# A change to a kernel

A Trainium2 kernel in Tile. Each change is traced through the code before it is run; then its result is given, and at the end why.

## The inputs

From the reference program:

~~~python
D_MODEL = 1024
BATCH = 1
SEQ = 512
DEPTH = 1
ROPE_THETA = 500000.0
NORM_EPS = 1e-6
BLOCK_Q = 128
MLA_HEADS = 8
MLA_NOPE_DIM = 64
MLA_ROPE_DIM = 32
MLA_QK_DIM = MLA_NOPE_DIM + MLA_ROPE_DIM
MLA_V_DIM = 64
MLA_Q_RANK = 384
MLA_KV_RANK = 256
MLA_WIDTH = MLA_HEADS * MLA_V_DIM
DIFF_HEADS = 4
DIFF_HEAD_DIM = 64
DIFF_V_DIM = 2 * DIFF_HEAD_DIM
DIFF_ROT_DIM = DIFF_HEAD_DIM // 4
DIFF_QK_WIDTH = DIFF_HEADS * 2 * DIFF_HEAD_DIM
DIFF_WIDTH = DIFF_HEADS * DIFF_V_DIM
N_BRANCHES = 2
IN_SIZES = (MLA_Q_RANK, MLA_KV_RANK, MLA_ROPE_DIM, DIFF_QK_WIDTH, DIFF_QK_WIDTH, DIFF_WIDTH, N_BRANCHES * D_MODEL)
IN_WIDTH = MLA_Q_RANK + MLA_KV_RANK + MLA_ROPE_DIM + 2 * DIFF_QK_WIDTH + DIFF_WIDTH + N_BRANCHES * D_MODEL
FFN_HIDDEN = ((-(-8 * D_MODEL // 3) + 255) // 256) * 256
CHUNK = 64
Q_BLOCK = 128
HEAD_DIM = 64
FOX_HEADS = 8
DSA_HEADS = 8
IDX_HEADS = 8
IDX_DIM = 32
TOPK_MAX = 256
ROPE_FRACTION = 4
D_FF = 2816
N_SUBLAYERS = 3
FOX_WIDTH = FOX_HEADS * HEAD_DIM
def setup_inputs(seed=0):
    out = dict(first_inputs(seed))
    for name, value in second_inputs(seed + 1).items():
        if name != "x":
            out[name + "_2"] = value
    return out
def setup_inputs(seed=0):
    import zlib
    import numpy as np
    out = dict(_drawn_inputs(seed))
    spreads = {}
    factors = {'norm_mix_g': 3.104,
     'b_gate': 3.25,
     'mla_q_norm_g': 8.0,
     'mla_kv_norm_g': 8.0,
     'diff_lambda_k1': 8.0,
     'diff_lambda_q2': 8.0,
     'diff_subln_g': 6.659,
     'norm_ffn_g': 4.01,
     'norm_final_g': 2.887,
     'ada_b_2': 3.695,
     'norm_g_2': 4.34,
     'fox_f_bias_2': 64.0,
     'fox_qk_g_2': 8.0,
     'dsa_qk_g_2': 8.0}
    for name, (base, spread) in spreads.items():
        noise = np.random.default_rng([zlib.crc32(name.encode()), seed]).standard_normal(out[name].shape)
        drawn = base * np.exp(spread * noise) if base else spread * noise
        out[name] = jnp.asarray(drawn.astype(out[name].dtype))
    for name, factor in factors.items():
        out[name] = (out[name] * factor).astype(out[name].dtype)
    return out
~~~

## The kernel

This version passes the check below. Parts that the changes do not touch are left out, as marked.

~~~python
import logging
import math
from contextlib import ExitStack
import numpy as np
import concourse.bass as bass
import concourse.tile as tile
from concourse import mybir
from concourse._compat import with_exitstack
F32 = mybir.dt.float32
F32R = mybir.dt.float32r
I32 = mybir.dt.int32
AF = mybir.ActivationFunctionType
OP = mybir.AluOpType
AX = mybir.AxisListType
P = 128
S = 512
NT = S // P
D = 1024
KD = D // P
FF = 2816
KF = FF // P
EPS = 1e-6
BIG = 1.0e30
CHUNK = 64
TOPK = 128
WST, WHL = 3, 3
HEAD, TAIL = 3, 3
LAT1, LAT2 = 1600.0, 3900.0
_VROWS = [("b_gate", 16), ("mla_q_norm_g", 3), ("mla_kv_norm_g", 2),
          ("diff_subln_g", 1), ("norm_ffn_g", 8), ("norm_final_g", 8), ("norm_g_2", 24), ("c_2", 8)]
_VOFF = {}
# ... lines 32 to 35 left out
_VFOX = _o
_VN = _o + 2
# ... lines 38 to 43 left out
C_TRI, C_CAU, C_CHK, C_ONE, C_FR = 0, 128, 640, 768, 896
C_FOX = C_FR + NF1 + NF2
C_SEL = C_FOX + 18
C_N = C_SEL + P
# ... lines 48 to 66 left out
def tile_two_blocks(ctx: ExitStack, tc: tile.TileContext, A: dict, out: bass.AP, dbg=None, stop=None):
    nc = tc.nc
    PE, ACT, DVE, POOL, SP = nc.tensor, nc.scalar, nc.vector, nc.gpsimd, nc.sync
    PSUM = bass.MemoryType.PSUM
    dbg = dbg or {}
    def bc(ap, shape):
        return ap.to_broadcast(shape)
    def flat(name):
        ap = A[name]
        n = 1
        for s in ap.shape:
            n *= s
        return ap.tensor, ap.offset, n
    def rows(name, n0=0, n=None):
        t, o, tot = flat(name)
        n = tot // P if n is None else n
        return bass.AP(tensor=t, offset=o + n0 * P, ap=[[P, n], [1, P]])
    def bcast_rows(name, off, n):
        t, o, _ = flat(name)
        return bass.AP(tensor=t, offset=o + off, ap=[[0, P], [1, n]])
    def dump(name, ap):
        if name in dbg:
            SP.dma_start(dbg[name], ap)
    def mark(n):
        if "marks" in dbg:
            dbg["marks"].append((n, int(nc.get_next_instruction_name().split("-")[1])))
    const = ctx.enter_context(tc.tile_pool(name="const", bufs=1))
    xp = ctx.enter_context(tc.tile_pool(name="xp", bufs=1))
    hp = ctx.enter_context(tc.tile_pool(name="hp", bufs=1))
    wp = ctx.enter_context(tc.tile_pool(name="wp", bufs=1))
    tp = ctx.enter_context(tc.tile_pool(name="tp", bufs=1))
    pp = ctx.enter_context(tc.tile_pool(name="pp", bufs=1, space=PSUM))
    def psd():
        return pp.tile([P, 512], F32, name="psd", tag="d", bufs=4)
    def pst():
        return pp.tile([P, 512], F32, name="pst", tag="tr", bufs=1)
    def pss():
        return pp.tile([P, 512], F32, name="pss", tag="s", bufs=2)
    def pso():
        return pp.tile([P, 512], F32, name="pso", tag="o", bufs=1)
    HALVES = ((0, 256), (256, 512))
    WHOLE = ((0, 512),)
    w_in = A["w_in"][0]
    w_in2 = A["w_in_2"][0]
    ctx.enter_context(tc.manual_schedule(engines={mybir.EngineType.PE}))
    clock = [0.0]
    agenda = []
    def pe(ns):
        clock[0] += ns
        while agenda and agenda[0][0] <= clock[0]:
            agenda.pop(0)[1]()
    def later(ns, f):
        agenda.append((clock[0] + ns, f))
        agenda.sort(key=lambda a: a[0])
    def flush():
        while agenda:
            agenda.pop(0)[1]()
    p0 = ExitStack()
    pre = p0.enter_context(tc.tile_pool(name="pre", bufs=1))
    ident = const.tile([P, P], F32, name="ident")
    SP.dma_start(ident, A["ident"])
    vm = pre.tile([8, P], F32, name="vm")
    ACT.dma_start(vm, rows("norm_mix_g"))
    xN = pre.tile([P, NT, D], F32, name="xN")
# ... lines 131 to 133 left out
    CC = const.tile([P, C_N], F32, name="CC")
    POOL.dma_start(CC, A["consts"])
    dsag = const.tile([P, 2, 64], F32, name="dsag")
    POOL.dma_start(dsag.rearrange("p a b -> p (a b)"), bcast_rows("dsa_qk_g_2", 0, 128))
    foxb = const.tile([P, 8], F32, name="foxb")
# ... lines 139 to 141 left out
    chk = CC[:, C_CHK:C_CHK + P]
    def causal(t):
        return CC[:, C_CAU + 384 - P * t:C_CAU + 512]
    def parts(pool, n, tag, rows_=P, cols_=S):
        return [(pool.tile([rows_, cols_], F32R, name=f"{tag}h{k}", tag=f"{tag}h{k}"),
                 pool.tile([rows_, cols_], F32R, name=f"{tag}l{k}", tag=f"{tag}l{k}")) for k in range(n)]
    mark("setup")
    gm = const.tile([P, 8], F32, name="gm")
    ps = pst()
# ... lines 151 to 167 left out
    def rsqrt_of(v, n):
        nt_ = tp.tile([P, 3, n], F32, name="nt_", tag=f"nt{n}", bufs=2)
        y, u, nv = nt_[:, 0], nt_[:, 1], nt_[:, 2]
        DVE.tensor_scalar(u.bitcast(I32), v.bitcast(I32), 1, None, op0=OP.logical_shift_right)
        DVE.tensor_scalar(y.bitcast(I32), u.bitcast(I32), -1.0, float(0x5f3759df), op0=OP.mult, op1=OP.add)
        DVE.tensor_scalar(nv, v, -0.5, None, op0=OP.mult)
        for _ in range(3):
            DVE.tensor_tensor(u, y, y, op=OP.mult)
            DVE.tensor_tensor(u, u, nv, op=OP.mult)
            DVE.scalar_tensor_tensor(y, u, 1.5, y, op0=OP.add, op1=OP.mult)
        return y
    def rstd_of(ssum, n, width):
        v = tp.tile([P, n], F32, name="v_", tag=f"v{n}", bufs=2)
        DVE.tensor_scalar(v, ssum, 1.0 / width, EPS, op0=OP.mult, op1=OP.add)
        return rsqrt_of(v, n)
    def load_w(W, r0, nk, c0, ncol, eng=None):
        st = wp.tile([P, 1024], F32, name="wst", tag="wst", bufs=WST)
# ... lines 185 to 190 left out
        hi = wp.tile([P, 1024], F32R, name="whi", tag="whi", bufs=WHL)
        lo = wp.tile([P, 1024], F32R, name="wlo", tag="wlo", bufs=WHL)
# ... lines 193 to 196 left out
    def split(kt, m):
        r, k0 = [], 0
        while k0 < kt:
            n = min(m, kt - k0)
            r.append((k0, n))
            k0 += n
        return r
    def col_pieces(W, kt, c0, eng=None):
        n = -(-kt // 8)
        per = -(-kt // n)
        r = []
        for k0, n_ in split(kt, per):
            hi, lo = load_w(W, k0 * P, n_, c0, P, eng)
            r += [(hi[:, k], lo[:, k]) for k in range(n_)]
        return r
    def mm3(ps, a, b, first, last):
        PE.matmul(ps, a[0], b[0], start=first, stop=False)
        PE.matmul(ps, a[0], b[1], start=False, stop=False)
        PE.matmul(ps, a[1], b[0], start=False, stop=last)
    def sl(a, s):
        return a[0][:, s], a[1][:, s]
    def gemm_T(items, acts, kt):
        for W, c0, ev in items:
            ws = col_pieces(W, kt, c0)
            ps = psd()
            for k in range(kt):
                mm3(ps, ws[k], acts[k], k == 0, k == kt - 1)
                if k == kt - 1:
                    ev(ps, 0, S)
                pe(648)
                yield 648
    def gemm_T_halves(items, acts, kt, after=None, k_outer=False):
        ws = [col_pieces(W, kt, c0, POOL if k_outer else None) for W, c0, _ in items]
        for a, b in HALVES:
# ... lines 231 to 246 left out
            if after:
                after(a, b)
    def gemm_N(*a):
        run(gemm_Ng(*a))
    def gemm_Ng(W, c0, ncol, acts, kt, evac):
        pq = [psd() for _ in range(NT)]
        for k0, nk in split(kt, 1024 // ncol):
            hi, lo = load_w(W, k0 * P, nk, c0, ncol)
            for t in range(NT):
                for k in range(nk):
                    mm3(pq[t][:, :ncol], sl(acts[k0 + k], slice(t * P, (t + 1) * P)), (hi[:, k], lo[:, k]),
                        k0 + k == 0, k0 + k == kt - 1)
                    if k0 + k == kt - 1:
                        evac(pq[t][:, :ncol], t)
                    ns = 3 * max(107.0, ncol / 2.4)
                    pe(ns)
                    yield ns
    def run(g):
        for _ in g:
            pass
    def weave(main, fill):
        debt = 0.0
        for want in main:
            debt += want
            while debt > 0:
                n = next(fill, None)
                if n is None:
                    break
                debt -= n
        run(fill)
    def chain(*gs):
        for g in gs:
            if callable(g):
                g()
            else:
                yield from g
    def bcast_tok(r, cols):
        ps = pss()
        for i, c in enumerate(cols):
            PE.transpose(ps[:, i * P:(i + 1) * P], r[:, c:c + 1].to_broadcast([P, P]), ident)
        return ps
    class Stat:
        def __init__(self, name):
            self.acc = tp.tile([P, S], F32, name="acc" + name, tag="acc" + name, bufs=1)
            self.seen = set()
        def add(self, x, a, b, scale=1.0):
            for a, b, o in ([(a, b, 0)] if b - a <= 256 else [(a, a + 256, 0), (a + 256, b, 256)]):
                xx = x[:, o:o + b - a]
                if a not in self.seen:
                    ACT.activation(self.acc[:, a:b], xx, AF.Square, scale=scale)
                    self.seen.add(a)
                else:
                    sq = tp.tile([P, b - a], F32, name="sq", tag="sq", bufs=2)
                    ACT.activation(sq, xx, AF.Square, scale=scale)
                    DVE.tensor_tensor(self.acc[:, a:b], self.acc[:, a:b], sq, op=OP.add)
        def sums(self, a, b, ps, c0):
            for i in range((b - a) // P):
                s = a + i * P
                PE.matmul(ps[:, c0 + i:c0 + i + 1], self.acc[:, s:s + P], ones[:, 0:1],
                          start=True, stop=True)
    def norm_half(x, R, a, b, g, sh, acts):
        for k in range(KD):
            xn = tp.tile([P, b - a], F32, name="xn", tag="xn", bufs=2)
            hi, lo = acts[k]
            DVE.scalar_tensor_tensor(xn, x[k][:, a:b], g(k), R, op0=OP.mult, op1=OP.mult)
            if sh is None:
                ACT.activation(hi[:, a:b], xn, AF.Copy)
                DVE.tensor_tensor(lo[:, a:b], xn, hi[:, a:b].bitcast(F32), op=OP.subtract)
            else:
                ACT.activation(hi[:, a:b], xn, AF.Identity, bias=sh(k))
                DVE.scalar_tensor_tensor(lo[:, a:b], xn, sh(k), hi[:, a:b].bitcast(F32),
                                         op0=OP.add, op1=OP.subtract)
    def norm_T(x, stat, g, sh):
        acts = parts(hp, KD, "h")
        def half(a, b):
            def first():
                pv = pst()
                stat.sums(a, b, pv, 0)
                r = rstd_of(pv[:, 0:2], 2, D)
                later(LAT2, lambda: second(r))
            def second(r):
                R = bcast_tok(r, (0, 1))
                norm_half(x, R[:, :b - a], a, b, g, sh, acts)
            later(LAT1, first)
        return acts, half
    def apply_rope(ap, x, H, o, half, tab):
# ... lines 333 to 337 left out
        tt = [ap.tile([P, 512], F32, name="rp", tag="sc", bufs=3)[:, :n].rearrange(
            "p (t h i) -> p t h i", t=NT, h=H) for _ in range(3)]
        DVE.tensor_tensor(tt[0], x1, cb, op=OP.mult)
        DVE.tensor_tensor(tt[1], x2, sb, op=OP.mult)
        DVE.tensor_tensor(tt[2], x1, sb, op=OP.mult)
        DVE.tensor_tensor(x1, tt[0], tt[1], op=OP.subtract)
        DVE.tensor_tensor(x2, x2, cb, op=OP.mult)
        DVE.tensor_tensor(x2, x2, tt[2], op=OP.add)
    def turn(src, rows_, hi, lo, scale=None, bank=psd):
        ps = bank()
        for t in range(NT):
            PE.transpose(ps[:rows_, t * P:(t + 1) * P], src(t), ident)
        if scale is None:
            ACT.activation(hi, ps[:rows_], AF.Copy)
            DVE.tensor_tensor(lo, ps[:rows_], hi.bitcast(F32), op=OP.subtract)
        else:
            ACT.activation(hi, ps[:rows_], AF.Copy, scale=scale)
            DVE.scalar_tensor_tensor(lo, ps[:rows_], scale, hi.bitcast(F32), op0=OP.mult, op1=OP.subtract)
    def head_parts(pool, src, rows_, nm, scale=None, bank=psd):
        hi = pool.tile([P, S], F32R, name=nm + "h", tag=nm + "h", bufs=2)
        lo = pool.tile([P, S], F32R, name=nm + "l", tag=nm + "l", bufs=2)
        turn(src, rows_, hi[:rows_], lo[:rows_], scale, bank)
        return hi, lo
    def attention(ap, maps, fill):
        n = len(maps) * NT
        qk, st, ex_late, exs = {}, {}, [], {}
        def prep(m):
            if m < len(maps):
                p = maps[m]["prep"]
                qk[m] = p() if p else qk[m - 1]
                if maps[m]["extra"]:
                    ex_late.append((m, maps[m]["extra"]))
        def scores(i):
            m, t = divmod(i, NT)
            M = maps[m]
            q, k = qk[m]
            w = P * (t + 1)
            qs = slice(t * P, (t + 1) * P)
            st[i] = [one_map(M, m, t, q, k, w, qs, *r) for r in zip(M["rows"], M["sums"])]
            if "pair" in M:
                M["pair"](t, *(sc[:, :w] for sc in st[i]))
            st[i] = st[i][0]
        def one_map(M, m, t, q, k, w, qs, rows, sums):
            r0, r1 = rows
            ps = pss()
            PE.matmul(ps[:, :w], q[0][r0:r1, qs], k[0][r0:r1, :w], start=True, stop=False)
# ... lines 384 to 392 left out
            sc = ap.tile([P, S], F32, name="sc", tag="sc", bufs=3)
            mn = ap.tile([P, 1], F32, name="mn", tag="mn", bufs=4)
            DVE.tensor_tensor_reduce(sc[:, :w], ps[:, :w], M["mask"](t), scale=1.0, scalar=3.0e38,
                                     op0=OP.add, op1=OP.min, accum_out=mn)
            ACT.activation(sc[:, :w], sc[:, :w], AF.Exp, bias=mn, scale=-1.0,
                           accum_out=sums[:, t:t + 1])
            return sc
        def turned(i):
            t = i % NT
            w = P * (t + 1)
            pt = pst()
            for j in range(t + 1):
                PE.transpose(pt[:, j * P:(j + 1) * P], st[i][:, j * P:(j + 1) * P], ident)
            pe(107.0 * (t + 1))
            pT = ap.tile([P, S], F32, name="pT", tag="pT", bufs=2)
            (ACT.copy if t % 2 else DVE.tensor_copy)(pT[:, :w], pt[:, :w])
            st[i] = pT
        po = {}
        def values(i):
            m, t = divmod(i, NT)
            M = maps[m]
            if t == 0:
                po[m] = pso()
            pT = st.pop(i)
            for j in range(t + 1):
                PE.matmul(M["po"](po[m], t), pT[:, j * P:(j + 1) * P], M["V"](j), start=j == 0, stop=j == t)
            pe(213.0 * (t + 1))
            if t == NT - 1:
                M["done"](po.pop(m))
        prep(0)
        for i in range(n + 2):
            if i < n:
                scores(i)
            yield fill * 0.5
            if 0 <= i - 1 < n:
                turned(i - 1)
            if i % NT == 1 and i < n:
                prep(i // NT + 1)
            yield fill * 0.25
            if 0 <= i - 2 < n:
                values(i - 2)
            yield fill * 0.25
    MOD = const.tile([P, 72], F32, name="MOD")
    ada = A["ada_w_2"][0]
    ada_state = {"i": 0}
    def ada_group(fp):
# ... lines 439 to 442 left out
        acc = fp.tile([P, 512], F32, name="ada", tag="ada", bufs=2)
        for q in range(4):
            st = wp.tile([P, 1024], F32, name="wst", tag="wst", bufs=WST)
            v = st.rearrange("p (k c) -> p k c", k=2)
            SP.dma_start(v, ada[q * 256:q * 256 + 256, i * 512:i * 512 + 512].rearrange("(k p) c -> p k c", p=P))
            for k in range(2):
                kc = cond[:, 2 * q + k:2 * q + k + 1]
                if q + k == 0:
                    DVE.tensor_scalar(acc, v[:, k], kc, None, op0=OP.mult)
                else:
                    DVE.scalar_tensor_tensor(acc, v[:, k], kc, acc, op0=OP.mult, op1=OP.add)
        v = fp.tile([P, 512], F32, name="ada", tag="ada", bufs=2)
        DVE.transpose(v, acc)
        g = i % 6
        if g == 0:
            ada_state["sums"] = fp.tile([P, 96], F32, name="ada_red", tag="ada_red", bufs=2)
        ada_red = ada_state["sums"]
        DVE.tensor_reduce(ada_red[:, 16 * g:16 * g + 16], v.rearrange("p (c j) -> p c j", j=32), axis=AX.X, op=OP.add)
        def columns():
            s = i // 6
            ps = pso()
            PE.matmul(ps[:, :96], CC[:, C_SEL:C_SEL + P], ada_red, start=True, stop=True)
            for q in range(4):
                r = slice(32 * q, 32 * q + 32)
                DVE.tensor_tensor(MOD[r, 24 * s:24 * s + 24],
                                  ps[r, :96].rearrange("p (c q) -> p c q", q=4)[:, :, q],
                                  VC[r, 128 + 24 * s:128 + 24 * s + 24], op=OP.add)
            mods(s)
        if g == 5:
            later(9000, columns)
    def ffn(x, acts, w1, w3, w2, gate, stat_add, after, tick=None):
        with tc.tile_pool(name="ffn", bufs=1, reuse_waits="tile") as fp:
            hid = parts(fp, KF, "f")
            sil = {}
            def ev_gate(m):
                def ev(ps, a, b):
                    if a == 0:
                        sil[m] = fp.tile([P, S], F32, name="sil", tag="sil", bufs=2)
                    ACT.activation(sil[m][:, a:b], ps, AF.Silu)
                return ev
            def ev_up(m):
                def ev(ps, a, b):
                    hf = fp.tile([P, b - a], F32, name="hf", tag="hf", bufs=2)
                    DVE.tensor_tensor(hf, ps, sil[m][:, a:b], op=OP.mult)
                    hi, lo = hid[m]
                    ACT.activation(hi[:, a:b], hf, AF.Copy)
                    DVE.tensor_tensor(lo[:, a:b], hf, hi[:, a:b].bitcast(F32), op=OP.subtract)
                return ev
# ... lines 491 to 498 left out
            def ev_down(m):
                def ev(ps, a, b):
                    if gate is None:
                        DVE.tensor_tensor(x[m][:, a:b], ps, x[m][:, a:b], op=OP.add)
                    else:
                        DVE.scalar_tensor_tensor(x[m][:, a:b], ps, gate(m), x[m][:, a:b],
                                                 op0=OP.mult, op1=OP.add)
                    stat_add(m, a, b)
                return ev
# ... lines 508 to 510 left out
    s0 = const.tile([P, NT], F32, name="s0")
    for t in range(NT):
        sqj = pre.tile([P, D], F32, name="sqj", tag="sqj", bufs=1)
        ACT.activation(sqj, xN[:, t], AF.Square, accum_out=s0[:, t:t + 1])
    r0 = const.tile([P, NT], F32, name="r0")
    DVE.tensor_copy(r0, rstd_of(s0, NT, D))
    def sumsq_heads(x, H, dim, pool, n=NT):
        ss = tp.tile([P, n * H], F32, name="ss", tag=f"ss{n * H}", bufs=2)
        per = min(n, max(1, 512 // (H * dim)))
        for t in range(0, n, per):
            sq = pool.tile([P, 512], F32, name="sqh", tag="pT", bufs=2)
            v = sq[:, :per * H * dim].rearrange("p (t h d) -> p t h d", t=per, h=H)
            ACT.activation(v, x[:, t:t + per], AF.Square)
            DVE.tensor_reduce(ss[:, t * H:(t + per) * H].rearrange("p (t h) -> p t h", t=per), v,
                              axis=AX.X, op=OP.add)
        return ss
    def gate_items(W, c0, dst, bias, R=None):
        def mk(m):
            def ev(ps, a, b):
                d = dst(m)[:, a:b]
                if R is not None:
                    DVE.tensor_tensor(d, ps, R[:, a:b], op=OP.mult)
                    ACT.activation(d, d, AF.Tanh, scale=0.5, bias=bias(m))
                else:
                    ACT.activation(d, ps, AF.Tanh, scale=0.5)
            return ev
        return [(W, c0 + m * P, mk(m)) for m in range(KD)]
    def merge_first(t2):
        def mk(m):
            def ev(ps, a, b):
                d = t2[m][:, a:b]
                DVE.scalar_tensor_tensor(d, d, 1.0, ps, op0=OP.add, op1=OP.mult)
            return ev
        return mk
    nB = 10
    def merge(ap, t1, t2, mg):
        def mk(m):
            def ev(ps, a, b):
                sm = ap.tile([P, S], F32, name="sm", tag="sc", bufs=3)
                DVE.scalar_tensor_tensor(sm, t1[m], 1.0, ps, op0=OP.add, op1=OP.mult)
                DVE.tensor_tensor(sm, sm, t2[m], op=OP.add)
                hi = ap.tile([P, S], F32R, name="mgh", tag="T2", bufs=8)
                lo = ap.tile([P, S], F32R, name="mgl", tag="B", bufs=nB)
                ACT.activation(hi, sm, AF.Copy)
                DVE.tensor_tensor(lo, sm, hi.bitcast(F32), op=OP.subtract)
                mg.append((hi, lo))
            return ev
# ... lines 558 to 560 left out
    with tc.tile_pool(name="a1", bufs=1, reuse_waits="tile") as ap:
        sums = ap.tile([P, 64], F32, name="sums")
        rs = ap.tile([P, 64], F32, name="rs")
        v1 = ap.tile([P, P], F32, name="v1", tag="T2", bufs=8)
        v2 = ap.tile([P, P], F32, name="v2", tag="T2", bufs=8)
        for n, c in _VROWS:
            POOL.dma_start(v1[_VOFF[n]:_VOFF[n] + c, :], rows(n))
        t_, o_, _ = flat("fox_qk_g_2")
# ... lines 569 to 573 left out
        pi = ap.tile([8, P], I32, name="pi", tag="T2", bufs=8)
        POOL.dma_start(pi[0:4, :], rows("positions"))
        POOL.dma_start(pi[4:8, :], rows("positions_2"))
        lamv = ap.tile([P, 4, 64], F32, name="lamv", tag="T2", bufs=8)
# ... lines 578 to 580 left out
        PJ = ap.tile([P, NT, 1568], F32, name="PJ", tag="PJ")
        def ev_pj(g):
            def ev(ps, t):
                ACT.activation(PJ[:, t, 392 * g:392 * g + 392], ps, AF.Copy, scale=r0[:, t:t + 1])
            return ev
        gemm_N(w_in, o1, 392, h, KD, ev_pj(0))
        mark("tables")
        VC = const.tile([P, 128 + 72 + 8], F32, name="VC")
        ps = pst()
        PE.transpose(ps[:, :_VN], v1[:_VN, :], ident[:_VN, :_VN])
        PE.transpose(ps[:, 128:200], v2[:72, :], ident[:72, :72])
        pf = ap.tile([8, P], F32, name="pf", tag="T2", bufs=8)
# ... lines 593 to 597 left out
        def col(name, k=0):
            o = _VOFF[name] + k
            return VC[:, o:o + 1]
        derived = const.tile([P, 32], F32, name="derived")
# ... lines 602 to 606 left out
        foxgq = derived[:, 17:18]
        DVE.tensor_scalar(foxgq, VC[:, _VFOX:_VFOX + 1], -0.125, None, op0=OP.mult)
        foxgk = VC[:, _VFOX + 1:_VFOX + 2]
        cond = derived[:, 18:26]
        ACT.activation(cond, VC[:, _VOFF["c_2"]:_VOFF["c_2"] + 8], AF.Silu)
        NFA = NF1 + NF2
        rope = const.tile([P, 2, NT, NFA], F32, name="rope")
        ang = ap.tile([P, NT, NFA], F32, name="ang", tag="T2", bufs=8)
# ... lines 615 to 617 left out
        kk = ap.tile([P, NT, NFA], F32, name="kk", tag="T2", bufs=8)
        MAGIC = 12582912.0
        DVE.tensor_scalar(kk, ang, 1.0 / (2.0 * math.pi), MAGIC, op0=OP.mult, op1=OP.add)
        DVE.tensor_scalar(kk, kk, MAGIC, None, op0=OP.subtract)
# ... lines 622 to 631 left out
        def table(o, half):
            return rope[:, 0, :, o:o + half], rope[:, 1, :, o:o + half]
        lam4 = const.tile([P, 4], F32, name="lam4")
        lj = ap.tile([P, 64], F32, name="lj", tag="T2", bufs=8)
# ... lines 636 to 645 left out
        R0 = ap.tile([P, S], F32, name="R0")
        ACT.copy(R0, bcast_tok(r0, range(NT)))
        mark("ropediff")
        krN = ap.tile([P, NT, 1, 32], F32, name="krN")
# ... lines 650 to 657 left out
        B = lambda nm: ap.tile([P, S], F32R, name=nm, tag="B", bufs=nB)
        t2 = [ap.tile([P, S], F32, name=f"t2_{m}", tag="T2", bufs=8) for m in range(KD)]
        oTd = [(xp.tile([P, S], F32R, name=f"odh{k}", tag=f"x{2 * k}"),
                xp.tile([P, S], F32R, name=f"odl{k}", tag=f"x{2 * k + 1}")) for k in range(4)]
        def mk_diff(hh):
            s0_, s1_ = (sums[:, 8 * hh + 4 * i:8 * hh + 4 * i + 4] for i in range(2))
            r0_, r1_ = (rs[:, 8 * hh + 4 * i:8 * hh + 4 * i + 4] for i in range(2))
            def prep():
                q = head_parts(ap, lambda t: dqN[:, t, 2 * hh:2 * hh + 2].rearrange("p h d -> p (h d)"), P, "q", -0.125)
                k = head_parts(ap, lambda t: dkN[:, t, 2 * hh:2 * hh + 2].rearrange("p h d -> p (h d)"), P, "k")
                return q, k
            def pair(t, p0, p1):
                c = slice(t, t + 1)
                DVE.reciprocal(r1_[:, c], s1_[:, c])
                DVE.scalar_tensor_tensor(r1_[:, c], r1_[:, c], nlam, s0_[:, c], op0=OP.mult, op1=OP.mult)
                DVE.scalar_tensor_tensor(p0, p1, r1_[:, c], p0, op0=OP.mult, op1=OP.add)
            def done(po):
                DVE.reciprocal(r0_, s0_)
                o = ap.tile([P, NT, P], F32, name="odN", tag="oN", bufs=2)
                DVE.tensor_tensor(o, po.rearrange("p (t d) -> p t d", t=NT), r0_[:, :, None].to_broadcast([P, NT, P]),
                                  op=OP.mult)
                rd = rstd_of(sumsq_heads(o[:, :, None, :], 1, P, ap), NT, P)
                DVE.tensor_tensor(o, o, rd[:, :, None].to_broadcast([P, NT, P]), op=OP.mult)
                later(7000, lambda: turn(lambda t: o[:, t], P, oTd[hh][0], oTd[hh][1], g08))
            return dict(prep=prep, rows=[(0, 64), (64, 128)], mask=causal,
                        V=lambda j: dvN[:, j, hh], po=lambda p, t: p[:, t * P:(t + 1) * P],
                        sums=[s0_, s1_], extra=None, pair=pair, done=done)
        maps = [mk_diff(hh) for hh in range(4)]
# ... lines 686 to 688 left out
        def lat_items(c0, n, dst, g, stat):
            def mk(m):
                def ev(ps, a, b):
                    hi, lo = dst[m]
                    stat.add(ps, 0, S)
                    ACT.activation(hi, ps, AF.Copy, scale=col(g, m))
                    DVE.scalar_tensor_tensor(lo, ps, col(g, m), hi.bitcast(F32), op0=OP.mult, op1=OP.subtract)
                return ev
            return [(w_in, c0 + m * P, mk(m)) for m in range(n)]
        filler = chain(gemm_T(lat_items(0, 3, qlT, "mla_q_norm_g", sq_), h, KD),
                       gemm_T(lat_items(384, 2, klT, "mla_kv_norm_g", sk_), h, KD),
                       gemm_T(gate_items(w_in, 2208 + 1024, lambda m: t2[m],
                                         lambda m: hb[:, 8 + m:9 + m], R0), h, KD))
# ... lines 702 to 706 left out
        vl = ap.tile([P, 8], F32, name="vl")
        r02 = ap.tile([P, 8], F32, name="r02")
# ... lines 709 to 711 left out
        DVE.tensor_tensor(vl, vl, r02, op=OP.mult)
        DVE.tensor_scalar(vl, vl, EPS, None, op0=OP.add)
        y = rsqrt_of(vl, 8)
        rl = ap.tile([P, 8], F32, name="rl")
# ... lines 716 to 719 left out
        mqk = ap.tile([P, NT, 1536], F32, name="mqk", tag="PJ")
        mqN = mqk[:, :, 0:768].rearrange("p t (h d) -> p t h d", h=8)
        mkN = mqk[:, :, 768:1536].rearrange("p t (h d) -> p t h d", h=8)
        mvN = ap.tile([P, NT, 8, 64], F32, name="mvN")
# ... lines 724 to 727 left out
        def ev_kv(hf):
            def ev(ps, t):
                v = ps.rearrange("p (h d) -> p h d", h=4)
                s = rl[:, 4 + t:5 + t]
                ACT.activation(mkN[:, t, 4 * hf:4 * hf + 4, 0:64], v[:, :, 0:64], AF.Copy, scale=s)
                ACT.activation(mvN[:, t, 4 * hf:4 * hf + 4, :], v[:, :, 64:128], AF.Copy, scale=s)
            return ev
# ... lines 735 to 741 left out
        def t1_of(m):
            while len(t1) <= m:
                t1.append(ap.tile([P, S], F32, name="t1", tag="B", bufs=nB))
            return t1[m]
        oTm = {}
        def pair_done(hh, c, on, oT_at):
            def done(po):
                r = rs[:, c:c + 4]
                DVE.reciprocal(r, sums[:, c:c + 4])
                if hh % 2 == 0:
                    on[hh // 2] = ap.tile([P, NT, 2, 64], F32, name="oN", tag="oN", bufs=2)
                o = on[hh // 2]
                DVE.tensor_tensor(o[:, :, hh % 2], po[:, :256].rearrange("p (t d) -> p t d", t=NT),
                                  r[:, :, None].to_broadcast([P, NT, 64]), op=OP.mult)
                if hh % 2:
                    hi, lo = oT_at(hh // 2)
                    later(2500, lambda: turn(lambda t: o[:, t].rearrange("p h d -> p (h d)"), P, hi, lo))
            return done
        on = {}
        oTm = [(xp.tile([P, S], F32R, name=f"omh{k}", tag=f"x{2 * k}"),
                xp.tile([P, S], F32R, name=f"oml{k}", tag=f"x{2 * k + 1}")) for k in range(4)]
        def mk_mla(hh):
            c = 32 + hh * 4
            def prep():
                q = head_parts(ap, lambda t: mqN[:, t, hh], 96, "q")
                k = head_parts(ap, lambda t: mkN[:, t, hh], 96, "k")
                return q, k
            return dict(prep=prep, rows=[(0, 96)], mask=causal, V=lambda j: mvN[:, j, hh],
                        po=lambda p, t: p[:, t * 64:t * 64 + 64], sums=[sums[:, c:c + 4]], extra=None,
                        done=pair_done(hh, c, on, lambda k: oTm[k]))
        m2 = merge_first(t2)
        brd = [(A["w_branch_diff"][0], m * P, m2(m)) for m in range(KD)]
        filler = chain(gemm_T(brd, oTd, 4), gemm_T(gate_items(w_in, 2208, t1_of, lambda m: hb[:, m:m + 1], R0), h, KD))
        for _ in range(8):
            next(filler)
        weave(attention(ap, [mk_mla(hh) for hh in range(8)], 45.0e3 / 34), filler)
# ... lines 778 to 782 left out
        x = [xp.tile([P, S], F32, name=f"x{k}", tag=f"x{k}") for k in range(KD)]
        mark("out1")
        st = Stat("a")
        def ev_out1(m):
            def ev(ps, a, b):
                DVE.scalar_tensor_tensor(x[m][:, a:b], ps, 0.5, x[m][:, a:b], op0=OP.mult, op1=OP.add)
                st.add(x[m][:, a:b], a, b)
            return ev
        its = [(A["w_out"][0], m * P, ev_out1(m)) for m in range(KD)]
        def xT(k):
            xr = ap.tile([P, NT, P], F32, name="xr", tag="pT", bufs=2)
            SP.dma_start(xr, xsrc[:, :, k * P:(k + 1) * P])
            def f():
                ps = pss()
                for t in range(NT):
                    PE.transpose(ps[:, t * P:(t + 1) * P], xr[:, t], ident)
                ACT.copy(x[k], ps)
            return f
# ... lines 801 to 807 left out
    def both(m, a, b):
        st1.add(x[m][:, a:b], a, b)
        st2.add(x[m][:, a:b], a, b, scale=col("norm_final_g", m))
    GS = const.tile([P, 24], F32, name="GS")
    G5 = const.tile([P, 24], F32, name="G5")
    def gs(s):
        return lambda k: GS[:, 8 * s + k:8 * s + k + 1]
    def shf(s):
        return lambda k: MOD[:, 24 * s + k:24 * s + k + 1]
    def mods(s):
        o = _VOFF["norm_g_2"] + 8 * s
        DVE.scalar_tensor_tensor(GS[:, 8 * s:8 * s + 8], MOD[:, 24 * s + 8:24 * s + 16], 1.0, VC[:, o:o + 8],
                                 op0=OP.add, op1=OP.mult)
        DVE.tensor_scalar(G5[:, 8 * s:8 * s + 8], MOD[:, 24 * s + 16:24 * s + 24], 0.5, None, op0=OP.mult)
    GF = const.tile([P, 8], F32, name="GF")
    def half_final(a, b):
# ... lines 824 to 826 left out
        def first():
# ... lines 828 to 830 left out
            v = tp.tile([P, 4], F32, name="vf", tag="vf", bufs=2)
            q = tp.tile([P, 2], F32, name="qf", tag="qf", bufs=2)
# ... lines 833 to 839 left out
        def second(y, q):
            R2 = bcast_tok(q, (0, 1))
            R1 = bcast_tok(y, (0, 1))
            norm_half(x, R2[:, :b - a], a, b, lambda k: GF[:, k:k + 1], shf(0), half_final.h)
            for k in range(KD):
                DVE.scalar_tensor_tensor(x[k][:, a:b], x[k][:, a:b], col("norm_final_g", k), R1[:, :b - a],
                                         op0=OP.mult, op1=OP.mult)
        later(LAT1, first)
    def tick(every, last):
        def f(i, fp):
            if i % every == 0 and ada_state["i"] < last:
                ada_group(fp)
        return f
    ffn(x, h, A["w_ffn_gate"][0], A["w_ffn_up"][0], A["w_ffn_down"][0], None, both, half_final, tick(6, 6))
    h = half_final.h
    mark("ffn2")
    def one_stat(st):
        return lambda m, a, b: st.add(x[m][:, a:b], a, b)
    st = Stat("a")
    nxt = {}
    def half_mix(a, b):
        if a == 0:
            nxt["h"], nxt["f"] = norm_T(x, st, gs(1), shf(1))
        nxt["f"](a, b)
    ffn(x, h, A["ffn1_w1_2"][0], A["ffn1_w3_2"][0], A["ffn1_w2_2"][0],
        lambda m: G5[:, m:m + 1], one_stat(st), half_mix, tick(3, 18))
    h = nxt["h"]
    nB = 8
    with tc.tile_pool(name="a2", bufs=1, reuse_waits="tile") as ap:
        sums = ap.tile([P, 64], F32, name="sums")
        rs = ap.tile([P, 64], F32, name="rs")
        t2 = [ap.tile([P, S], F32, name=f"t2_{m}", tag="T2", bufs=8) for m in range(KD)]
        gate_a = gate_items(w_in2, 2480, lambda m: t2[m], None)
        gemm_T_halves(gate_a[:HEAD], h, KD, k_outer=True)
        flush()
        mark("small")
        smN = ap.tile([P, NT, 432], F32, name="smN")
        gemm_N(w_in2, ((1536, 8), (2056, 424)), 432, h, KD, lambda ps, t: ACT.copy(smN[:, t], ps))
        mark("logsig")
        ffb = ap.tile([P, NT, 8], F32, name="ffb")
        DVE.tensor_tensor(ffb, smN[:, :, 0:8], foxb[:, None, :].to_broadcast([P, NT, 8]), op=OP.add)
        lg = [ap.tile([P, 32], F32, name=f"lg{i}") for i in range(4)]
        z = ffb.rearrange("p t h -> p (t h)")
        DVE.tensor_scalar(lg[0], z, -1.0, None, op0=OP.mult)
        DVE.tensor_tensor(lg[0], lg[0], z, op=OP.min)
        ACT.activation(lg[0], lg[0], AF.Exp)
        DVE.tensor_scalar(lg[1], lg[0], 1.0, None, op0=OP.add)
        ACT.activation(lg[2], lg[1], AF.Ln)
        DVE.tensor_scalar(lg[3], lg[1], -1.0, None, op0=OP.add)
        DVE.tensor_tensor(lg[3], lg[0], lg[3], op=OP.subtract)
        DVE.reciprocal(lg[1], lg[1])
        DVE.tensor_tensor(lg[3], lg[3], lg[1], op=OP.mult)
        DVE.tensor_tensor(lg[2], lg[2], lg[3], op=OP.add)
        DVE.scalar_tensor_tensor(lg[2], z, 0.0, lg[2], op0=OP.min, op1=OP.subtract)
# ... lines 894 to 900 left out
        DVE.tensor_scalar(iwN, iwN, 8 ** -0.5, None, op0=OP.mult)
        def head_norm(x, H):
            r = rstd_of(sumsq_heads(x, H, 64, ap), NT * H, 64)
            DVE.tensor_tensor(x, x, r.rearrange("p (t h) -> p t h", t=NT)[:, :, :, None].to_broadcast(
                [P, NT, H, 64]), op=OP.mult)
        mark("projfox")
        fqN = ap.tile([P, NT, 8, 64], F32, name="fqN", tag="A0")
        fkN = ap.tile([P, NT, 8, 64], F32, name="fkN", tag="A1")
        fvN = ap.tile([P, NT, 8, 64], F32, name="fvN", tag="A2")
        gemm_N(w_in2, 0, 512, h, KD, lambda ps, t: ACT.copy(fqN[:, t].rearrange("p h d -> p (h d)"), ps))
        head_norm(fqN, 8)
        Fs = ap.tile([P, NT, 32], F32, name="Fs")
        Fr = ap.tile([P, NT, 8], F32R, name="Fr")
        Ff = ap.tile([P, NT, 8], F32, name="Ff")
        FT = ap.tile([32, S], F32, name="FT")
        FM = ap.tile([32, S], F32R, name="FM")
        fc = CC[:32, C_FOX:C_FOX + 18]
        def fsum():
            psF = pso()
            for t in range(NT):
                for u in range(t + 1):
                    PE.matmul(psF[:, 8 * t:8 * t + 8], tri if u == t else ones, lg[2][:, 8 * u:8 * u + 8],
                              start=u == 0, stop=u == t)
            DVE.tensor_copy(Ff, psF[:, :32].rearrange("p (t h) -> p t h", t=NT))
            ACT.activation(Fr, Ff, AF.Copy)
            for i in (0, 2):
                DVE.tensor_copy(Fs[:, :, 8 * i:8 * i + 8], Fr.bitcast(F32))
                DVE.tensor_tensor(Fs[:, :, 8 * i + 8:8 * i + 16], Ff, Fr.bitcast(F32), op=OP.subtract)
            later(4000, frows)
        def frows():
            psx = pso()
            for t in range(NT):
                PE.transpose(psx[:32, t * P:(t + 1) * P], Fs[:, t], ident)
            ACT.copy(FT, psx[:32])
            DVE.tensor_scalar(FM, FT, fc[:, 16:17], fc[:, 17:18], op0=OP.mult, op1=OP.add)
        iq, ik = [], []
        ik4 = ap.tile([P, NT, 4, 32], F32, name="ik4", tag="pT", bufs=2)
        DVE.tensor_copy(ik4, ikN.to_broadcast([P, NT, 4, 32]))
        def turn_iq(k):
            iq.append(head_parts(ap, lambda t: iqN[:, t, 4 * k:4 * k + 4].rearrange("p h d -> p (h d)"), P, "q",
                                 bank=pst))
        def turn_ik():
            ik.extend(head_parts(ap, lambda t: ik4[:, t].rearrange("p h d -> p (h d)"), P, "k", bank=pst))
        later(1000, lambda: turn_iq(0))
        later(4000, lambda: turn_iq(1))
        later(7000, turn_ik)
        later(10000, fsum)
        gemm_N(w_in2, 512, 512, h, KD, lambda ps, t: ACT.copy(fkN[:, t].rearrange("p h d -> p (h d)"), ps))
        head_norm(fkN, 8)
        mark("index")
        bias = [chk] + [ap.tile([P, P * (t + 1)], F32, name=f"wk{t}") for t in range(1, NT)]
        def index():
            for t in range(1, NT):
                w = P * (t + 1)
                qs = slice(t * P, (t + 1) * P)
                wk = bias[t]
                for hh in range(8):
                    rr = slice(32 * (hh % 4), 32 * (hh % 4) + 32)
                    tpos = (32 * (hh % 4), 0)
                    ah, al = iq[hh // 4]
                    ps = pss()
                    PE.matmul(ps[:, :w], ah[rr, qs], ik[0][rr, :w], start=True, stop=False, tile_position=tpos)
                    PE.matmul(ps[:, :w], ah[rr, qs], ik[1][rr, :w], start=False, stop=False, tile_position=tpos)
                    PE.matmul(ps[:, :w], al[rr, qs], ik[0][rr, :w], start=False, stop=True, tile_position=tpos)
                    rl_ = ap.tile([P, S], F32, name="rl_", tag="sc", bufs=3)
                    ACT.activation(rl_[:, :w], ps[:, :w], AF.Relu, scale=32 ** -0.5)
                    if hh == 0:
                        DVE.tensor_scalar(wk, rl_[:, :w], iwN[:, t, 0:1], None, op0=OP.mult)
                    else:
                        DVE.scalar_tensor_tensor(wk, rl_[:, :w], iwN[:, t, hh:hh + 1], wk, op0=OP.mult, op1=OP.add)
                    yield 850
                DVE.tensor_tensor(wk[:, w - P:], wk[:, w - P:], chk, op=OP.subtract)
        weave(index(), gemm_Ng(w_in2, 1024, 512, h, KD,
                               lambda ps, t: ACT.copy(fvN[:, t].rearrange("p h d -> p (h d)"), ps)))
        def keep_round(t, r):
            wk = bias[t]
            m8 = ap.tile([P, 8], F32, name="m8", tag="m8", bufs=2)
            DVE.max(out=m8, in_=wk)
            DVE.match_replace(out=wk, in_to_replace=m8, in_values=wk, imm_value=-3.0e38)
            if r == TOPK // 8 - 1:
                w = P * (t + 1)
                DVE.tensor_scalar(wk, wk, -2.0e38, BIG, op0=OP.is_gt, op1=OP.mult)
                DVE.tensor_tensor(wk[:, w - P:], wk[:, w - P:], chk, op=OP.add)
        rounds = [(t, r) for t in range(1, NT) for r in range(TOPK // 8)]
        mark("attfox")
        on = {}
        B = lambda nm: ap.tile([P, S], F32R, name=nm, tag="B", bufs=nB)
        oTf = [(B("ofh"), B("ofl")) for _ in range(4)]
        def mk_fox(hh):
            def prep():
                g = hh // 2
                q = head_parts(ap, lambda t: fqN[:, t, 2 * g:2 * g + 2].rearrange("p h d -> p (h d)"), P, "q", foxgq)
                k = head_parts(ap, lambda t: fkN[:, t, 2 * g:2 * g + 2].rearrange("p h d -> p (h d)"), P, "k", foxgk)
                return q, k
            def extra():
                fs = ap.tile([32, S], F32R, name="fs", tag="fs", bufs=1)
                DVE.tensor_scalar(fs, FT, fc[:, hh:hh + 1], fc[:, 8 + hh:9 + hh], op0=OP.mult, op1=OP.add)
                return fs, FM
            i = hh % 2
            return dict(prep=prep if i == 0 else None, rows=[(64 * i, 64 * i + 64)], mask=causal,
                        V=lambda j: fvN[:, j, hh], po=lambda p, t: p[:, t * 64:t * 64 + 64],
                        sums=[sums[:, 4 * hh:4 * hh + 4]], extra=extra,
                        done=pair_done(hh, 4 * hh, on, lambda k: oTf[k]))
        filler = chain(gemm_T(gate_a[HEAD:], h, KD))
        weave(attention(ap, [mk_fox(hh) for hh in range(8)], 25.5e3 / 34), filler)
        for t, r in rounds:
            keep_round(t, r)
        mark("projdsa")
        dqN = ap.tile([P, NT, 8, 64], F32, name="dq2N", tag="A0")
        gemm_N(w_in2, 1544, 512, h, KD, lambda ps, t: ACT.copy(dqN[:, t].rearrange("p h d -> p (h d)"), ps))
        head_norm(dkN, 1)
        for t in range(NT):
            DVE.tensor_tensor(dkN[:, t], dkN[:, t], dsag[:, 1:2, :], op=OP.mult)
        apply_rope(ap, dkN, 1, 0, 8, table(NF1, 8))
        head_norm(dqN, 8)
        for t in range(NT):
            DVE.tensor_tensor(dqN[:, t], dqN[:, t], dsag[:, 0:1, :].to_broadcast([P, 8, 64]), op=OP.mult)
        apply_rope(ap, dqN, 8, 0, 8, table(NF1, 8))
        dk2 = ap.tile([P, NT, 2, 64], F32, name="dk2", tag="pT", bufs=2)
        DVE.tensor_copy(dk2, dkN.to_broadcast([P, NT, 2, 64]))
        mark("brfox")
        m2 = merge_first(t2)
        run(gemm_T([(A["w_br_fox_2"][0], m * P, m2(m)) for m in range(KD)], oTf, 4))
        kk_ = head_parts(ap, lambda t: dk2[:, t].rearrange("p h d -> p (h d)"), P, "k")
        mark("attdsa")
        t1 = []
        on = {}
        oTs = [ap.tile([P, 4, S], F32R, name=f"oTs{i}", tag=f"A{i + 1}") for i in range(2)]
        def mk_dsa(hh):
            def prep():
                g = hh // 2
                return head_parts(ap, lambda t: dqN[:, t, 2 * g:2 * g + 2].rearrange("p h d -> p (h d)"), P, "q",
                                  -0.125), kk_
            i = hh % 2
            c = 32 + 4 * hh
            return dict(prep=prep if i == 0 else None, rows=[(64 * i, 64 * i + 64)], mask=lambda t: bias[t],
                        V=lambda j: dvN[:, j], po=lambda p, t: p[:, t * 64:t * 64 + 64],
                        sums=[sums[:, c:c + 4]], extra=None,
                        done=pair_done(hh, c, on, lambda k: (oTs[0][:, k], oTs[1][:, k])))
        filler = chain(gemm_T(gate_items(w_in2, 3504, t1_of, None), h, KD))
        weave(attention(ap, [mk_dsa(hh) for hh in range(8)], 33.0e3 / 34), filler)
        mark("brdsa")
        mg = []
        m1 = merge(ap, t1, t2, mg)
        run(gemm_T([(A["w_br_dsa_2"][0], m * P, m1(m)) for m in range(KD)],
                   [(oTs[0][:, k], oTs[1][:, k]) for k in range(4)], 4))
        mark("out2")
        st = Stat("a")
        def ev_out2(m):
            def ev(ps, a, b):
                DVE.scalar_tensor_tensor(x[m][:, a:b], ps, G5[:, 8 + m:9 + m], x[m][:, a:b], op0=OP.mult, op1=OP.add)
                st.add(x[m][:, a:b], a, b)
            return ev
        its = [(A["w_out_2"][0], m * P, ev_out2(m)) for m in range(KD)]
        run(gemm_T(its[:-TAIL], mg, KD))
        h, half = norm_T(x, st, gs(2), shf(2))
        gemm_T_halves(its[-TAIL:], mg, KD, half)
    mark("ffn3")
    outv = out[0].rearrange("(t p) d -> p t d", p=P)
    def finish(m, a, b):
        later(1500, lambda: finish_(m, a, b))
    def finish_(m, a, b):
        ps = pst()
        ot = tp.tile([P, S], F32, name="ot", tag="accb", bufs=1)
        n = (b - a) // P
        for i in range(n):
            PE.transpose(ps[:, i * P:(i + 1) * P], x[m][:, a + i * P:a + (i + 1) * P], ident)
        ACT.copy(ot[:, :b - a], ps[:, :b - a])
        SP.dma_start(outv[:, a // P:b // P, m * P:(m + 1) * P], ot[:, :b - a].rearrange("p (t d) -> p t d", t=n))
    ffn(x, h, A["ffn2_w1_2"][0], A["ffn2_w3_2"][0], A["ffn2_w2_2"][0], lambda m: G5[:, 16 + m:17 + m], finish, None)
    flush()
_OUT = ((1, S, D), "float32")
def kernel(**inputs):
# ... lines 1074 to 1077 left out
    try:
# ... lines 1079 to 1083 left out
        for name, a in feeds.items():
            arrays[f"in_{name}_dram"] = a
            aps[name] = nc.dram_tensor(f"in_{name}_dram", a.shape, mybir.dt.from_np(a.dtype),
                                       kind="ExternalInput").ap()
        o = nc.dram_tensor("out_0_dram", _OUT[0], mybir.dt.from_np(np.dtype(_OUT[1])), kind="ExternalOutput").ap()
# ... lines 1089 to 1095 left out
~~~

## The check

Each version is built for the chip and then run in the instruction-level simulator with its race detector on. The run must end, and the outputs must be finite and agree with the reference within bounds. A version can fail by a data race, a semaphore race, a deadlock, NaN or inf, wrong values, a read of memory that it has not written, or a refusal by the build. The simulator fills memory that was never written with NaN and refuses most reads of bytes that still belong to an earlier tile. Tile gives a tile its slot at its first write; tiles of one tag take their slots in the order in which the code first writes them, while other ready work may be reordered; a deadlock over slots is found when the kernel is built. The race detector takes semaphore waits and drains, with what follows from them, as order. Queue order serves between TensorE's matmuls and transposes, except in the row-tile case below; on another engine it does not order a compute instruction's write after an earlier compute instruction's read, whatever the distance. It also counts as data races, when nothing orders them, two engines on one PSUM bank and 32-partition quadrant, reads included; two matmuls from different row tiles of one tiling mode into one bank and quadrant; and two Pool instructions in which different Q7 cores both read or both write the same 16 partitions, the cores being counted from each operand's start partition. A wait on an engine's compute instruction covers its earlier compute instructions. Most reads of SBUF or PSUM bytes last written under another tensor's name are refused, padding included.

## Change 1, to the kernel above

~~~diff
--- before.py
+++ after.py
@@ -358,6 +358,12 @@
         lo = pool.tile([P, S], F32R, name=nm + "l", tag=nm + "l", bufs=2)
         turn(src, rows_, hi[:rows_], lo[:rows_], scale, bank)
         return hi, lo
+    def early(M, ns):
+        f = M["prep"]
+        def g():
+            qk = f(pst)
+            M["prep"] = lambda: qk
+        later(ns, g)
     def attention(ap, maps, fill):
         n = len(maps) * NT
         qk, st, ex_late, exs = {}, {}, [], {}
@@ -970,8 +976,6 @@
                         DVE.scalar_tensor_tensor(wk, rl_[:, :w], iwN[:, t, hh:hh + 1], wk, op0=OP.mult, op1=OP.add)
                     yield 850
                 DVE.tensor_tensor(wk[:, w - P:], wk[:, w - P:], chk, op=OP.subtract)
-        weave(index(), gemm_Ng(w_in2, 1024, 512, h, KD,
-                               lambda ps, t: ACT.copy(fvN[:, t].rearrange("p h d -> p (h d)"), ps)))
         def keep_round(t, r):
             wk = bias[t]
             m8 = ap.tile([P, 8], F32, name="m8", tag="m8", bufs=2)
@@ -987,10 +991,12 @@
         B = lambda nm: ap.tile([P, S], F32R, name=nm, tag="B", bufs=nB)
         oTf = [(B("ofh"), B("ofl")) for _ in range(4)]
         def mk_fox(hh):
-            def prep():
+            def prep(bank=psd):
                 g = hh // 2
-                q = head_parts(ap, lambda t: fqN[:, t, 2 * g:2 * g + 2].rearrange("p h d -> p (h d)"), P, "q", foxgq)
-                k = head_parts(ap, lambda t: fkN[:, t, 2 * g:2 * g + 2].rearrange("p h d -> p (h d)"), P, "k", foxgk)
+                q = head_parts(ap, lambda t: fqN[:, t, 2 * g:2 * g + 2].rearrange("p h d -> p (h d)"), P, "q", foxgq,
+                               bank)
+                k = head_parts(ap, lambda t: fkN[:, t, 2 * g:2 * g + 2].rearrange("p h d -> p (h d)"), P, "k", foxgk,
+                               bank)
                 return q, k
             def extra():
                 fs = ap.tile([32, S], F32R, name="fs", tag="fs", bufs=1)
@@ -1001,8 +1007,16 @@
                         V=lambda j: fvN[:, j, hh], po=lambda p, t: p[:, t * 64:t * 64 + 64],
                         sums=[sums[:, 4 * hh:4 * hh + 4]], extra=extra,
                         done=pair_done(hh, 4 * hh, on, lambda k: oTf[k]))
+        maps = [mk_fox(hh) for hh in range(8)]
+        early(maps[0], 10000)
+        weave(index(), gemm_Ng(w_in2, 1024, 512, h, KD,
+                               lambda ps, t: ACT.copy(fvN[:, t].rearrange("p h d -> p (h d)"), ps)))
+        mark("attfox2")
+        flush()
         filler = chain(gemm_T(gate_a[HEAD:], h, KD))
-        weave(attention(ap, [mk_fox(hh) for hh in range(8)], 25.5e3 / 34), filler)
+        for _ in range(4):
+            next(filler)
+        weave(attention(ap, maps, 23.0e3 / 34), filler)
         for t, r in rounds:
             keep_round(t, r)
         mark("projdsa")
~~~

### Trace

1. Diff inventory.
   - Hunk 1 adds `early(M, ns)`. It queues `g`, which calls `f(pst)` and replaces `M["prep"]` with a lambda returning the stored pair. It touches PSUM tag "tr" (bufs=1) and, through `head_parts`, SBUF tags "qh", "ql", "kh", "kl" (bufs=2 each).
   - Hunk 2 removes the `weave(index(), gemm_Ng(...))` call from its old place.
   - Hunk 3 gives the fox `prep` a `bank` argument, default `psd`, passed to both `head_parts` calls.
   - Hunk 4 builds `maps`, calls `early(maps[0], 10000)`, puts the index weave back, adds a mark and `flush()`, takes 4 filler steps ahead of attention, and lowers the fill to 23.0e3 / 34.

2. Moved definitions. The index weave now comes after `keep_round`, `rounds`, `on`, `B` and `oTf` are defined. `keep_round` is only called after attention, so `bias[t]` is complete in program order before the `DVE.max` that reads it. The `B(...)` calls only name tiles, and a slot is given at first write, so naming them earlier takes no space. `mk_fox` returns closures over `fqN`, `fkN` and `fvN`, and its slices of `sums` are views. Nothing here reads data early.

3. Inputs of the early prep. Does `g` read unwritten data? `fqN` is written by the gemm at column 0 and normalised by `head_norm(fqN, 8)`. `fkN` is written by the gemm at column 512 and normalised by `head_norm(fkN, 8)`. Both are traced before `early`. `foxgq` and `foxgk` come from `derived` and `VC`, written in the first block. `fvN` is not used by `prep`. The inputs are in place, under their own names.

4. Legality and interface. `bank` reaches `turn`, where `ps = bank()` gives a [128, 512] F32 tile, which is one 2 KiB bank whether it comes from `psd` or `pst`. Operands and engines are those of the existing `turn`. `attention` calls `p()` with no argument, and the replacement lambda takes none. For map 1, `prep` is None and `qk[0]` is reused. The interface closes.

5. When does `g` fire? `early` records the clock C and the deadline C + 10000. The earlier entries (`turn_iq` at 1000 and 4000, `turn_ik` at 7000, `fsum` at 10000, then `frows` 4000 later) were queued before a gemm of 4 × 8 = 32 steps. Each step is 3 × max(107, 512 / 2.4) = 640 ns, 20480 in total, so all of them have run.
   In the weave, `index()` yields 850 and does not call `pe`; only `gemm_Ng` moves the clock.
   - After index yield 1, debt 850 takes 2 gemm steps, clock C + 1280.
   - After yield 11, 9350 has been requested and 15 steps done, clock C + 9600. Nothing fires.
   - After yield 12, 10200 has been requested, which takes step 16, clock C + 10240. `g` runs inside that `pe(ns)`.
   Yields 1 to 8 are t = 1, hh = 0..7, and yields 9 to 12 are t = 2, hh = 0..3. So `g` is traced between t = 2, hh = 3 and t = 2, hh = 4.

6. Who holds the "q" slots then? In pool `a2` the first "qh"/"ql" tiles are those of `turn_iq(0)` and the second are those of `turn_iq(1)`. bufs=2, so both slots of each tag are occupied. The first "kh"/"kl" pair is `ik`, leaving one slot free. The q tile of `g` is the third of "qh"/"ql" and needs the slot of `iq[0]`.
   The matmuls use `ah, al = iq[hh // 4]`. The reads of `iq[0]` still to come are t = 3, hh = 0..3, three matmuls each. `iq[1]` is read at t = 2, hh = 4..7 and at t = 3, hh = 4..7. Neither is finished when `g` is traced.

7. Is that only a late write, with no cycle? The transposes for q go into the `pst` tile and need no q slot. `ACT.activation(hi, ps[:rows_], AF.Copy, scale=scale)` is the first write of the new "qh" tile, so it must wait until every accessor of `iq[0]` is done, t = 3 hh = 3 included. The same holds for the DVE write of `lo` in "ql". If PE could reach those index matmuls the wait would resolve, so the question becomes what PE has next.

8. PE's next work. PE is under `tc.manual_schedule(engines={mybir.EngineType.PE})`, so its instructions keep the order in which the code writes them. After the four q transposes, `g` calls `head_parts(... "k", foxgk, bank)`, whose `turn` takes another `pst()`. Tag "tr" has bufs=1, so the first k transpose needs the q `pst` tile released. That tile's readers are exactly the ACT write of `hi` and the DVE write of `lo` from step 7. The chain is:
   - the k transpose on PE waits for the "tr" slot;
   - the "tr" slot waits for the ACT and DVE readers of the q bank;
   - those readers write `hi` and `lo` and wait for the `iq[0]` slots;
   - the `iq[0]` slots wait for the t = 3, hh = 0..3 matmuls;
   - those matmuls stand behind the k transpose in PE order.
   That is a closed cycle.

9. Can anything open it? Using the other q slot does not help, since `iq[1]` is read at t = 3, hh = 4..7, later still. Reordering ACT or DVE does not help either, because the blocked instructions lack a slot. The pool option `reuse_waits="tile"` is not spelled out in the printed lines, yet no reuse may precede the old tile's remaining reads. With the 4-deep `psd`, the k transposes could have gone to another bank; the new argument selects the one-bank tag. In the old order the fox `prep(0)` came after the whole index weave, so all reads of `iq` preceded it on PE.

10. Remaining places. `flush()` after the weave finds the agenda empty of `g`, which fired at step 16. The four `next(filler)` calls draw on 5 items × 8 = 40 steps. The changed fill only shifts interleaving. These raise no separate fault.

11. Weighing. The operands, the inputs and the replaced `prep` all close. The cycle of step 8 rests on fixed numbers (firing after 12 of 24 index yields, two q slots, one "tr" slot, PE order) and does not depend on timing. A deadlock over slots is found when the kernel is built, before any simulated value exists. The forecast is a deadlock reported at build.

Verdict before the run: it deadlocks (chance of passing: 4 in 100).

### Result

The version deadlocked.

~~~text
DeadlockException: Deadlock detected!
Tile fs_10877 (needed by I-10878, InstTensorScalarPtr from kernel.py::1003) is waiting for a slot of tag 'fs' (without tag= or offset=, a tile's tag is its name) of pool 'a2' (bufs=1); all of that tag's slots are held by fs_10797.
Tile pst_10618 (needed by I-10619, InstMatmult from kernel.py::349) is waiting for a slot of tag 'tr' of pool 'pp' (bufs=1); all of that tag's slots are held by pst_10609.
Tile qh_10607 (needed by I-10614, InstActivation from kernel.py::354) is waiting for a slot of tag 'qh' (without tag= or offset=, a tile's tag is its name) of pool 'a2' (bufs=2); all of that tag's slots are held by qh_10255, qh_10279.
Tile whi_10866 (needed by I-10868, InstActivation from kernel.py::193) is waiting for a slot of tag 'whi' (without tag= or offset=, a tile's tag is its name) of pool 'wp' (bufs=3); all of that tag's slots are held by whi_10634, whi_10707, whi_10777.
Tile wst_11452 (needed by I-11453, InstDMACopy from kernel.py::189) is waiting for a slot of tag 'wst' (without tag= or offset=, a tile's tag is its name) of pool 'wp' (bufs=3); all of that tag's slots are held by wst_10864, wst_11053, wst_11257.
If the tiles on a line above must be live at the same time, raise bufs= for their tag or give some of them another tag.
  line 1103, in kernel: with tile.TileContext(nc) as tc:
~~~

## Trying a fix

Step 8 found this cycle: pst_10618 waits for pst_10609 on 'tr', while qh_10607 waits for qh_10255 or qh_10279. The deadline 10000 set it off. The prep must follow t = 3, hh = 3; a later deadline supplies that and keeps it inside the weave.

~~~diff
--- before.py
+++ after.py
@@ -1009,5 +1009,5 @@
                         done=pair_done(hh, 4 * hh, on, lambda k: oTf[k]))
         maps = [mk_fox(hh) for hh in range(8)]
-        early(maps[0], 10000)
+        early(maps[0], 17000)
         weave(index(), gemm_Ng(w_in2, 1024, 512, h, KD,
                                lambda ps, t: ACT.copy(fvN[:, t].rearrange("p h d -> p (h d)"), ps)))
~~~

Yield 19 asks for 16150 and ends at step 26, clock C + 16640; yield 20 asks for 17000 and takes step 27, C + 17280. There g follows every read of iq[0], so qh and ql get slots without later PE work. The k pair uses the free second slot beside ik. The other three lines should be followers of the blocked PE. The risk is a separate slot fault in the filler or the left-out lines, which seems small. Chance of passing: 90 in 100.

The patched version passed the check.

The run confirms the new deadline, and the 'fs', 'whi' and 'wst' lines went with the cycle. The patched version was not run on a chip. The patch cures the fault, and gives up firing at step 16 for step 27. "The prep must follow t = 3, hh = 3" holds only with two q slots and with q turned before k through the one 'tr' bank. A third slot for 'qh' and 'ql', if SBUF had room, would be another way. Turning k first would also open this cycle: k has a free slot, so its bank comes back, and no PE instruction before the index matmuls would wait for the q writes. Neither was run. The deadline depends on the printed step lengths.

## Why change 1 failed

A tile's first write waits for a slot whose earlier tile has no use left. Under `tc.manual_schedule`, PE keeps the order of the code, so no such use may stand behind a PE instruction that waits for that write. The rule comes from the slot counts, the PE order and the build's message. Before the change, `attention` called `prep(0)` only after the index weave had been traced in full.

On a chip. The build stops while the instructions are being ordered, so no program exists and nothing reaches a chip.

The trace in hindsight. The verdict was right. Steps 5 to 8 decided it, and the counts of 16 steps, 24 yields and 40 filler steps hold. One side remark in step 9 is false: "With the 4-deep `psd`, the k transposes could have gone to another bank". `gemm_Ng` opens `pq = [psd() for _ in range(NT)]`, four tiles, all first written in its first 8 of 32 steps and still accumulating at step 16, so no "d" bank was free. The patched version keeps two q slots and the one "tr" bank and changes only the deadline, which supports the count of step 5. The trace named no second fault, and the run showed none.

To carry over. When a prep is deferred by clock into a woven loop under fixed PE order, compute the step at which it fires and find, for every slot it takes in SBUF and PSUM, the uses that the slot still waits for. A use still to be traced is harmless as long as neither it nor any PE instruction traced before it waits, directly or through other work or another slot, for that slot to come free.
